# A change to a kernel

A Trainium2 kernel in Tile for eight cores. Each change is traced through the code before it is run; then its result is given, and at the end why.

## The inputs

From the reference program:

~~~python
D_MODEL = 1024
BATCH = 1
SEQ = 256
DEPTH = 1
D_MIX = D_MODEL
ATTN_HEADS = 8
HEAD_DIM = 64
D_ATTN = ATTN_HEADS * HEAD_DIM
CONV_GROUPS = 8
D_CONV = D_MIX - D_ATTN
CONV_WIDTH = 3
IDX_HEADS = 8
IDX_DIM = 64
MAX_TOPK = 256
Q_BLOCK = 128
PEER_HEADS = 8
PEER_KEYS = 128
PEER_EXPERTS = PEER_KEYS * PEER_KEYS
PEER_HALF = 128
PEER_QDIM = 2 * PEER_HALF
PEER_TOPK = 16
EPS = 1e-6
SPLITS = [D_ATTN, D_ATTN, D_ATTN, D_CONV, D_CONV, D_CONV, IDX_HEADS * IDX_DIM, IDX_DIM, IDX_HEADS]
D_IN = sum(SPLITS)
kernel_name = "hybrid_dsa_shortconv_peer_block"
_drawn_inputs = setup_float32
def setup_float32(seed: int = 0) -> dict:
    key = jax.random.key(0)
    ks = jax.random.split(key, 20)
    f32 = jnp.float32
    nrm = lambda k, shape, s: jax.random.normal(k, shape, f32) * s
    return {
        "x": nrm(ks[0], (BATCH, SEQ, D_MODEL), 1.0),
        "c": nrm(ks[1], (BATCH, D_MODEL), 1.0),
        "norm1_w": 1.0 + nrm(ks[2], (D_MODEL,), 0.02),
        "norm2_w": 1.0 + nrm(ks[3], (D_MODEL,), 0.02),
        "w_ada": nrm(ks[4], (D_MODEL, 6 * D_MODEL), D_MODEL ** -0.5),
        "b_ada": nrm(ks[5], (6 * D_MODEL,), 0.02),
        "w_in": nrm(ks[6], (D_MODEL, D_IN), D_MODEL ** -0.5),
        "q_norm_w": 1.0 + nrm(ks[7], (HEAD_DIM,), 0.02),
        "k_norm_w": 1.0 + nrm(ks[8], (HEAD_DIM,), 0.02),
        "conv_w": nrm(ks[9], (CONV_WIDTH, D_CONV), CONV_WIDTH ** -0.5),
        "conv_b": nrm(ks[10], (D_CONV,), 0.01),
        "attn_out_norm_w": 1.0 + nrm(ks[11], (D_ATTN,), 0.02),
        "conv_out_norm_w": 1.0 + nrm(ks[12], (D_CONV,), 0.02),
        "w_out": nrm(ks[13], (D_MIX, D_MODEL), D_MIX ** -0.5),
        "peer_wq": nrm(ks[14], (D_MODEL, PEER_HEADS * PEER_QDIM), D_MODEL ** -0.5),
        "peer_subkeys": nrm(ks[15], (PEER_HEADS, 2, PEER_KEYS, PEER_HALF), PEER_HALF ** -0.5),
        "peer_u": nrm(ks[16], (PEER_EXPERTS, D_MODEL), D_MODEL ** -0.5),
        "peer_v": nrm(ks[17], (PEER_EXPERTS, D_MODEL), PEER_HEADS ** -0.5),
    }
def setup_float32(seed=0):
    import zlib
    import numpy as np
    out = dict(_drawn_inputs(seed))
    spreads = {}
    factors = {'norm2_w': 10.736,
     'q_norm_w': 8.0,
     'k_norm_w': 8.0,
     'conv_b': 8.0,
     'attn_out_norm_w': 12.183,
     'conv_out_norm_w': 13.36}
    for name, (base, spread) in spreads.items():
        noise = np.random.default_rng([zlib.crc32(name.encode()), seed]).standard_normal(out[name].shape)
        drawn = base * np.exp(spread * noise) if base else spread * noise
        out[name] = __import__('jax').numpy.asarray(drawn.astype(out[name].dtype))
    for name, factor in factors.items():
        out[name] = (out[name] * factor).astype(out[name].dtype)
    return out
def setup_inputs():
    return {k: jnp.asarray(v).astype(jnp.bfloat16) for k, v in setup_float32(0).items()}
~~~

## The kernel

This version passes the check below. Parts that the changes do not touch are left out, as marked.

~~~python
import numpy as np
import concourse.bass as bass
from concourse import mybir
ALL = ("core_a", "core_b", "hbm")
BF = mybir.dt.bfloat16
F32 = mybir.dt.float32
OP = mybir.AluOpType
AF = mybir.ActivationFunctionType
AX = mybir.AxisListType
ET = mybir.EngineType
GROUPS = [list(range(8))]
EPS = 1e-6
NEG = -1e30
def input_shard_spec():
    return {
        "c": (None, ALL),
        "w_ada": (ALL, None),
        "conv_w": (None, ALL),
        "conv_b": (ALL,),
        "peer_subkeys": (ALL, None, None, None),
        "peer_u": (ALL, None),
        "peer_v": (ALL, None),
    }
def kernel(tc, ins, outs):
    with tc.manual_schedule(engines={ET.PE, ET.Activation, ET.DVE, ET.SP}):
        body(tc, ins, outs)
def body(tc, ins, outs):
    nc = tc.nc
    V, S, P, PE, SY = nc.vector, nc.scalar, nc.gpsimd, nc.tensor, nc.sync
    def bc(ap, axis, n):
        a = ap.unsqueeze(axis)
        shp = list(a.shape)
        shp[axis] = n
        return a.to_broadcast(shp)
    def gate(inst, dep):
        tc.add_manual_dep(
            inst.ins,
            dep.ins.name,
            mybir.DependencyInfo(mybir.DependencyClass.Sync, mybir.DependencyReason.DATA),
            reason="pace the loads",
        )
    def exchange(stream, outs_, moves, shared_ins=()):
        with tc.collective(
            replica_groups=GROUPS, shared_outs=outs_, shared_ins=list(shared_ins), sems=1, stream=stream
        ) as cc:
            (recv,) = cc.sems
            total = 0
            for o, i, kw in moves:
                total += cc.remote_dma_broadcast_einops(o, i, remote_sem=recv, **kw)
            extra = dict(acquire_for_writing=list(shared_ins)) if shared_ins else {}
            cc.wait_inc(recv, total, acquire=outs_, **extra)
# ... lines 52 to 57 left out
    ):
        pools = [sb]
        def t(shape, dt, name, tag=None):
            kw = {"tag": tag} if tag else {}
            return pools[-1].tile(shape, dt, name=name, **kw)
        early = tc.sbuf_pool(name="early", bufs=1)
        ep = early.__enter__()
        def te(shape, dt, name):
            return ep.tile(shape, dt, name=name)
        def mm_ps(name):
            return psm.tile([128, 512], F32, name=name, tag="mm")
        def ac_ps(name):
            return psv.tile([128, 512], F32, name=name, tag="acc")
        def tp_ps(name):
            return pst.tile([128, 1024], BF, name=name, tag="tp")
        c_sb = t([128, 1], BF, "c_sb")
        SY.dma_start(out=c_sb[:], in_=ins["c"][0, :].rearrange("(p o) -> p o", o=1))
        x_sb = te([128, 2, 1024], BF, "x_sb")
        for n in range(2):
            SY.dma_start(out=x_sb[:, n, :], in_=ins["x"][0][128 * n : 128 * n + 128, :])
        wada = te([128, 6144], BF, "wada")
        SY.dma_start(out=wada[:, 0:2048], in_=ins["w_ada"][:, 0:2048])
        vec = t([56, 128], BF, "vec")
        SY.dma_start(out=vec[0:48, :], in_=ins["b_ada"][:].rearrange("(k p) -> k p", p=128))
        SY.dma_start(out=vec[48:56, :], in_=ins["norm1_w"][:].rearrange("(k p) -> k p", p=128))
        pid = SY.partition_id()
        win = ins["w_in"]
        wt = te([128, 8, 520], BF, "wt")
        IQ, IK, Q, K, CC, CB, CX, VV, IW = 0, 64, 128, 192, 256, 320, 384, 448, 512
        def dyn_cols(dst, base, n):
            return SY.dma_start(
                out=wt[:, :, dst : dst + n],
                in_=win[:, bass.ds(pid * n + base, n)].rearrange("(k p) c -> p k c", p=128),
            )
        dyn_cols(IQ, 3072, 64)
        SY.dma_start(out=wt[:, :, IK : IK + 64], in_=win[:, 3584:3648].rearrange("(k p) c -> p k c", p=128))
        dyn_cols(IW, 3648, 1)
        d_q = dyn_cols(Q, 0, 64)
# ... lines 96 to 101 left out
        sk = t([128, 2, 128], BF, "sk")
        SY.dma_start(out=sk[:], in_=ins["peer_subkeys"][0].rearrange("h n m -> n h m"))
        SY.dma_start(out=wq[:], in_=ins["peer_wq"][:, bass.ds(pid * 256, 256)].rearrange("(k p) c -> p k c", p=128))
        causal = np.where(np.arange(256)[None, :] <= np.arange(256)[:, None], 0.0, NEG).astype(np.float32)
        table = np.full((8, 64, 128), NEG, np.float32)
        for r in range(8):
            table[r, 0:16] = causal[16 * r : 16 * r + 16, 0:128]
# ... lines 109 to 111 left out
        cneg = t([64, 128], F32, "cneg")
        SY.dma_start(out=cneg[:], in_=causal_d[bass.ds(pid * 64, 64), :])
        ve2 = t([21, 128], BF, "ve2")
        V.memset(ve2[:], 0.0)
        SY.dma_start(out=ve2[0:8, :], in_=ins["norm2_w"][:].rearrange("(k p) -> k p", p=128))
        SY.dma_start(out=ve2[8:12, :], in_=ins["attn_out_norm_w"][:].rearrange("(k p) -> k p", p=128))
        SY.dma_start(out=ve2[12:16, :], in_=ins["conv_out_norm_w"][:].rearrange("(k p) -> k p", p=128))
        SY.dma_start(out=ve2[16:19, 0:64], in_=ins["conv_w"][:, :])
        SY.dma_start(out=ve2[19:20, 0:64], in_=ins["conv_b"][:].rearrange("(o p) -> o p", o=1))
        SY.dma_start(out=ve2[20:21, 0:64], in_=ins["q_norm_w"][:].rearrange("(o p) -> o p", o=1))
        SY.dma_start(out=ve2[20:21, 64:128], in_=ins["k_norm_w"][:].rearrange("(o p) -> o p", o=1))
        x_own = t([32, 1024], BF, "x_own")
        for q in range(2):
            SY.dma_start(out=x_own[16 * q : 16 * q + 16, :], in_=ins["x"][0][bass.ds(pid * 16 + 128 * q, 16), :])
        d_w2 = SY.dma_start(out=wada[:, 2048:6144], in_=ins["w_ada"][:, 2048:6144])
        wo = sb.tile([128, 8, 1024], BF, name="wo", tag="wo")
        SY.dma_start(out=wo[:, 4:6, :], in_=ins["w_out"][512:768, :].rearrange("(k p) d -> p k d", p=128))
        d_wo = SY.dma_start(out=wo[:, 6:8, :], in_=ins["w_out"][768:1024, :].rearrange("(k p) d -> p k d", p=128))
        SY.dma_start(out=wo[:, 0:4, :], in_=ins["w_out"][0:512, :].rearrange("(k p) d -> p k d", p=128))
        v_sb = t([128, 16, 1024], BF, "v_sb")
        u_sb = [urp.tile([128, 4, 1024], BF, name=f"u_sb{g}", tag="u") for g in range(4)]
        def load_u(g):
            return SY.dma_start(
                out=u_sb[g][:],
                in_=ins["peer_u"][512 * g : 512 * g + 512, :].rearrange("(i j) d -> j i d", j=128),
            )
        d_u = [load_u(g) for g in range(4)]
        d_v = [
            SY.dma_start(
                out=v_sb[:, 4 * g : 4 * g + 4, :],
                in_=ins["peer_v"][512 * g : 512 * g + 512, :].rearrange("(i j) d -> j i d", j=128),
            )
            for g in range(4)
        ]
        h2 = t([128, 8, 2, 8, 16], BF, "h2")
        xr = t([128, 8, 33], F32, "xr")
# ... lines 148 to 150 left out
        idf = t([128, 128], F32, "idf")
        P.memset(idf[:], 0.0)
        P.affine_select(
            out=idf[:], in_=idf[:], compare_op=OP.not_equal, fill=1.0, base=0, pattern=[[-1, 128]], channel_multiplier=1
        )
        qa = t([128, 1280], BF, "qa")
        qb = t([64, 1280], BF, "qb")
        V.memset(qa[:], 0.0)
        V.memset(qb[:], 0.0)
        mneg = t([64, 256], BF, "mneg")
        V.memset(mneg[:], 0.0)
        zer = te([128, 256], BF, "zer")
        V.memset(zer[:], 0.0)
        eps_t = t([128, 1], F32, "eps_t")
        V.memset(eps_t[:], EPS)
        onesb = t([128, 128], BF, "onesb")
        V.memset(onesb[:], 1.0)
        blk64 = t([128, 128], F32, "blk64")
        V.memset(blk64[:], 0.0)
        V.memset(blk64[0:64, 0:64], 1.0 / 64)
        V.memset(blk64[64:128, 64:128], 1.0 / 64)
        up = te([64, 258], BF, "up")
        V.memset(up[:, 0:2], 0.0)
        sco = t([64, 128], F32, "sco")
        V.memset(sco[:], 0.0)
        def rsqrt(out, in_, scale):
            S.activation(out, in_, AF.Ln, bias=eps_t[0 : out.shape[0]], scale=scale)
            S.activation(out, out, AF.Exp, scale=-0.5)
        def warm(n):
            ps = ac_ps(f"warm{len(warmed)}")
            warmed.append(0)
            for _ in range(n):
                PE.matmul(ps[:, 0:256], lhsT=zer[:, 0:128], rhs=zer[:], start=True, stop=True)
        warmed = []
        idb = t([128, 128], BF, "idb")
        V.tensor_copy(idb[:], idf[:])
        th = t([128, 1], F32, "th")
        silu = t([128, 1], F32, "silu")
        shl = t([128, 2], BF, "shl")
        V.tensor_scalar(out=th[:], in0=c_sb[:], scalar1=-1.0, scalar2=80.0, op0=OP.mult, op1=OP.min)
        S.activation(th[:], th[:], AF.Exp)
        V.tensor_scalar_add(th[:], th[:], 1.0)
# ... lines 193 to 195 left out
        V.tensor_sub(shl[:, 1:2], silu[:], shl[:, 0:1])
        def mod_mm(b0, n, name):
            ps = ac_ps("modps" + name)
            for b in range(n):
                PE.matmul(
                    ps[:, 2 * b : 2 * b + 2], lhsT=wada[:, (b0 + b) * 128 : (b0 + b + 1) * 128], rhs=shl[:], start=True, stop=True
                )
            return ps
        def mod_send(ps, n, name, stream):
            part = t([128, n], F32, "modp" + name)
            last = V.tensor_reduce(
                out=part[:], in_=ps[:, 0 : 2 * n].rearrange("p (b two) -> p b two", two=2), axis=AX.X, op=OP.add
            )
            allp = t([128, 8, n], F32, "moda" + name)
            exchange(stream, [allp[:]], [(allp[:], part[:], dict(repeat="R p f -> S p R f"))])
            return allp, last
        def mod_sum(allp, b0, n, name):
            res = t([128, n], F32, "mod" + name)
            V.tensor_reduce(out=res[:], in_=allp[:].rearrange("p r b -> p b r"), axis=AX.X, op=OP.add)
            V.tensor_add(res[:], res[:], vT[:, b0 : b0 + n])
            return res
# ... lines 217 to 225 left out
        def diag(n):
            rsqrt(rr[:, n : n + 1], ss[:, n : n + 1], 1.0 / 1024)
            V.tensor_scalar_mul(dg[:, n, 0, :], idf[:], rr[:, n : n + 1])
            V.scalar_tensor_tensor(
                out=dg[:, n, 1, :], in0=idf[:], scalar=rr[:, n : n + 1], in1=dg[:, n, 0, :], op0=OP.mult, op1=OP.subtract
            )
# ... lines 232 to 250 left out
        V.scalar_tensor_tensor(out=a1[:], in0=mod1[:, 8:16], scalar=1.0, in1=vT[:, 48:56], op0=OP.add, op1=OP.mult)
# ... lines 252 to 256 left out
        iwp = pst.tile([128, 512], F32, name="iwp", tag="tp")
# ... lines 258 to 268 left out
        def dummy(n):
            for _ in range(n):
                PE.matmul(wps_[:, 0:256], lhsT=zer[:, 0:128], rhs=zer[:], start=True, stop=True)
        def h_low(k):
            PE.matmul(p1[:, 0:256], lhsT=wt[:, k, IQ : IQ + 128], rhs=hl[:, k, :], start=False, stop=(k == 7))
            dummy(1)
# ... lines 275 to 295 left out
        dummy(5)
        hi = te([128, 256], BF, "hi")
        lo = te([128, 256], BF, "lo")
        ikh = te([64, 256], BF, "ikh")
        ikl = te([64, 256], BF, "ikl")
        def bias_of(ps, m, name):
            b_ = t([m, 1], F32, name)
            V.tensor_reduce(out=b_[:], in_=ps[0:m, 256:258], axis=AX.X, op=OP.add)
            return b_
        b1 = bias_of(p1, 128, "b1")
        S.activation(hi[:], p1[:, 0:256], AF.Identity, bias=b1[:])
        V.scalar_tensor_tensor(out=lo[:], in0=p1[:, 0:256], scalar=b1[:], in1=hi[:], op0=OP.add, op1=OP.subtract)
        S.copy(ikh[:], hi[64:128, :])
        V.tensor_copy(ikl[:], lo[64:128, :])
# ... lines 310 to 312 left out
        def proj_pass(ps, col, m, src, start, stop):
            w = 258 if src is hh else 256
            for k in range(8):
                PE.matmul(
                    ps[0:m, 0:w], lhsT=wt[:, k, col : col + m], rhs=src[:, k, :], start=(start and k == 0), stop=(stop and k == 7)
                )
        scs = te([128, 384], F32, "scs")
        prods = ((hi, ikh), (lo, ikh), (hi, ikl))
        for n in range(2):
# ... lines 322 to 328 left out
            V.tensor_scalar(
                out=scs[:, off : off + w], in0=scp[:, 0:w], scalar1=0.0, scalar2=iw[:, n : n + 1], op0=OP.max, op1=OP.mult
            )
        rsum = dict(reduce="R (S p) f -> S p f", op=OP.add)
        exchange(
            "score",
            [sco[:]],
            [
                (sco[0:16, :], scs[:, 0:128], rsum),
                (sco[16:32, :], scs[:, 128:256], rsum),
                (sco[48:64, :], scs[:, 256:384], rsum),
            ],
            shared_ins=[scs[:]],
        )
        rep = t([64, 4, 32], BF, "rep")
        for a in range(2):
            rep_last = V.tensor_copy(rep[32 * a : 32 * a + 32], bc(idb[32 * a : 32 * a + 32, 32 * a : 32 * a + 32], 1, 4))
        gate(d_w2, rep_last)
        p2 = mm_ps("p2")
        proj_pass(p2, Q, 128, hh, True, False)
        proj_pass(p2, Q, 128, hl, False, True)
        b2 = bias_of(p2, 128, "b2")
        v2ps = tp_ps("v2ps")
        PE.transpose(v2ps[:, 0:21], ve2[:], idb[0:21, 0:21])
        vB = t([128, 21], F32, "vB")
        sqq = te([128, 256], F32, "sqq")
        qkb = te([128, 256], F32, "qkb")
        sq_last = S.activation(sqq[:], p2[:, 0:256], AF.Square, bias=b2[:])
        S.activation(qkb[:], p2[:, 0:256], AF.Identity, bias=b2[:])
        p3 = ac_ps("p3")
        proj_pass(p3, CC, 128, hh, True, True)
        msq = mm_ps("msq")
        PE.matmul(msq[:, 0:256], lhsT=blk64[:], rhs=sqq[:], start=True, stop=True)
        p4 = ac_ps("p4")
        proj_pass(p4, CX, 64, hh, True, True)
        vp = mm_ps("vp")
        for n in range(2):
            for e in range(2):
                for k in range(8):
                    PE.matmul(
                        vp[:, 64 * n : 64 * n + 64],
                        lhsT=hh[:, k, 128 * n : 128 * n + 128] if e == 0 else hh[:, k, 256:257].to_broadcast([128, 128]),
                        rhs=wt[:, k, VV : VV + 64],
                        start=(e == 0 and k == 0),
                        stop=(e == 1 and k == 7),
                    )
        xops = tp_ps("xops")
        for d in range(8):
            PE.transpose(xops[:, 32 * d : 32 * d + 32], x_own[:, 128 * d : 128 * d + 128], idb[0:32, 0:32])
        xo = t([128, 8, 32], F32, "xo")
        rn = te([128, 256], F32, "rn")
        qkn = te([128, 256], F32, "qkn")
        qkh = te([128, 256], BF, "qkh")
        qkl = te([128, 256], BF, "qkl")
        v_own = te([128, 2, 64], BF, "v_own")
        cc_sb = te([64, 256], F32, "cc_sb")
        cb_sb = te([64, 256], F32, "cb_sb")
        rsqrt(rn[:], msq[:, 0:256], 1.0)
        kall = t([128, 8, 256], BF, "kall")
        vall = t([128, 8, 128], BF, "vall")
        ycv = t([128, 9, 32], F32, "ycv")
        def qv(tile_):
            return tile_.rearrange("p (q s t) -> p q s t", q=2, s=8)
        a2a = dict(rearrange="R p q S t -> S p R q t")
        gath = dict(repeat="R p f -> S p R f")
        def qd(ap):
            return ap.rearrange("p r (q t) -> p r q t", q=2)
        def spread(ap):
            return ap.rearrange("p (r x) -> p r x", x=160)[:, :, 0:32].rearrange("p r (q t) -> p r q t", q=2)
        def send_qk():
            exchange(
                "qk",
                [kall[:], qa[:], qb[:]],
                [
                    (spread(qa[0:64]), qv(qkh[0:64, :]), a2a),
                    (spread(qa[64:128]), qv(qkh[0:64, :]), a2a),
                    (kall[0:64], qkh[64:128, :], gath),
                    (spread(qb[:]), qv(qkl[0:64, :]), a2a),
                    (kall[64:128], qkl[64:128, :], gath),
                ],
            )
        cps = mm_ps("cps")
        yc = te([64, 256], F32, "yc")
        bs = {}
        def step_qkn():
            bs[3] = b3 = bias_of(p3, 128, "b3")
            V.scalar_tensor_tensor(out=qkn[:], in0=qkb[:], scalar=vB[:, 20:21], in1=rn[:], op0=OP.mult, op1=OP.mult)
            S.activation(cc_sb[:], p3[0:64, 0:256], AF.Identity, bias=b3[0:64])
            S.copy(qkh[:], qkn[:])
            S.activation(cb_sb[:], p3[64:128, 0:256], AF.Identity, bias=b3[64:128])
            S.copy(v_own[:].rearrange("p n c -> p (n c)"), vp[:, 0:128])
            S.copy(xo[:], xops[:, 0:256].rearrange("p (d t) -> p d t", d=8))
        def step_qkl():
            V.tensor_sub(qkl[:], qkn[:], qkh[:])
            send_qk()
        def step_up():
            b4 = bias_of(p4, 64, "b4")
            V.scalar_tensor_tensor(out=up[:, 2:258], in0=p4[0:64, 0:256], scalar=b4[:], in1=cc_sb[:], op0=OP.add, op1=OP.mult)
            for j in range(3):
                PE.matmul(cps[0:64, 0:256], lhsT=dw[:, j, :], rhs=up[:, j : j + 256], start=(j == 0), stop=(j == 2))
            wq_transposes()
        def step_yc():
            yc_last = V.scalar_tensor_tensor(
                out=yc[:], in0=cps[0:64, 0:256], scalar=vB[0:64, 19:20], in1=cb_sb[:], op0=OP.add, op1=OP.mult
            )
            exchange(
                "vc",
                [vall[:], ycv[:]],
                [
                    (qd(ycv[0:64, 1:9]), qv(yc[:]), a2a),
                    (qd(ycv[64:128, 0:8]), qv(yc[:]), a2a),
                    (vall[:], v_own[:].rearrange("p n c -> p (n c)"), gath),
                ],
            )
            gate(d_wo, yc_last)
        skT = t([128, 2, 128], BF, "skT")
        wqT = [sb.tile([128, 1024], BF, name=f"wqT{h}", tag=f"lr{h}") for h in range(2)]
        skp = tp_ps("skp")
        for h in range(2):
            PE.transpose(skp[:, 128 * h : 128 * h + 128], sk[:, h, :], idb[:])
        def wq_transposes():
            S.copy(skT[:], skp[:, 0:256].rearrange("p (h n) -> p h n", h=2))
            for h in range(2):
                wp_ = tp_ps(f"wqp{h}")
                for k in range(8):
                    PE.transpose(wp_[:, 128 * k : 128 * k + 128], wq[:, k, 128 * h : 128 * h + 128], idb[:])
                S.copy(wqT[h][:], wp_[:])
        wqk = t([128, 8, 256], BF, "wqk")
        def wqk_block(k2):
            ps = mm_ps(f"wqkp{k2}")
            for kk in range(2):
                k = 2 * k2 + kk
                for h in range(2):
                    PE.matmul(
                        ps[:, 256 * kk + 128 * h : 256 * kk + 128 * h + 128],
                        lhsT=wqT[h][:, 128 * k : 128 * k + 128],
                        rhs=skT[:, h, :],
                        start=True,
                        stop=True,
                    )
            S.copy(wqk[:, 2 * k2 : 2 * k2 + 2, :], ps[:].rearrange("p (k n) -> p k n", k=2))
        sc = te([64, 128], F32, "sc")
        m8 = te([64, 64], F32, "m8")
        scw = te([64, 2, 128], F32, "scw")
        V.tensor_copy(vB[:], v2ps[:, 0:21])
        V.tensor_scalar_mul(vB[0:64, 20:21], vB[0:64, 20:21], 0.125)
        dw = te([64, 3, 64], BF, "dw")
        for j in range(3):
            V.tensor_scalar_mul(dw[:, j, :], idf[0:64, 0:64], vB[0:64, 16 + j : 17 + j])
        V.tensor_add(sc[:], sco[:], cneg[:])
        cur = sc[:]
        for r in range(8):
            V.max(out=m8[:, 8 * r : 8 * r + 8], in_=cur)
            if r < 7:
                nxt = scw[:, r % 2, :]
                V.match_replace(out=nxt, in_to_replace=m8[:, 8 * r : 8 * r + 8], in_values=cur, imm_value=-3e38)
                cur = nxt
            if r == 2:
                step_qkn()
            if r == 3:
                step_up()
            if r == 4:
                step_qkl()
            if r == 5:
                step_yc()
                m2ps = mod_mm(16, 32, "2")
            if r == 6:
                m2all, _ = mod_send(m2ps, 32, "2", "mod2")
        mb = t([32, 64], F32, "mb")
        mc = t([32, 64], F32, "mc")
        tm = t([32, 1], F32, "tm")
        tau = t([64, 1], F32, "tau")
        V.tensor_copy(mb[:], m8[32:64, :])
        V.tensor_tensor(out=mc[:], in0=m8[0:32, :], in1=mb[:, ::-1], op=OP.max)
        V.tensor_reduce(out=tm[:], in_=mc[:], axis=AX.X, op=OP.min)
        for a in range(2):
            V.tensor_scalar_max(tau[32 * a : 32 * a + 32], tm[:], -1e29)
        for a in range(2):
            asl = slice(32 * a, 32 * a + 32)
            V.tensor_scalar(
                out=mneg[asl, 128 * a : 128 * a + 128], in0=sc[asl], scalar1=tau[asl], scalar2=NEG, op0=OP.is_lt, op1=OP.mult
            )
        lg = [ac_ps(f"lg{h}") for h in range(2)]
        for h in range(8):
            a, g = h // 4, h % 4
            w = slice(160 * h - 32 * g, 160 * h - 32 * g + 128)
            PE.matmul(lg[a][:, 0:256], lhsT=qa[:, w], rhs=kall[:, h, :], start=(g == 0), stop=False, skip_group_check=True)
        for h in range(8):
            a, g = h // 4, h % 4
            w = slice(160 * h - 32 * g, 160 * h - 32 * g + 128)
            PE.matmul(lg[a][:, 0:256], lhsT=qb[:, w], rhs=kall[0:64, h, :], start=False, stop=False, skip_group_check=True)
        def out_sums(sq, name):
            ps = mm_ps("os" + name)
            for m in range(4):
                PE.matmul(ps[:, 0:32], lhsT=onesb[:], rhs=sq[:, m, :], start=(m == 0), stop=(m == 3))
            return ps
        def out_proj(yw, k0, name):
            ps = mm_ps("op" + name)
            for d in range(8):
                for m in range(4):
                    PE.matmul(
                        ps[:, 32 * d : 32 * d + 32],
                        lhsT=wo[:, k0 + m, 128 * d : 128 * d + 128],
                        rhs=yw[:, m, :],
                        start=(m == 0),
                        stop=(m == 3),
                    )
            return ps
        ycs = ycv[:, 1:9, :].rearrange("p (m two) t -> p m two t", two=2)[:, :, 0, :]
        ywc = t([128, 4, 32], BF, "ywc")
        V.tensor_tensor(out=ywc[:], in0=ycs, in1=bc(vB[:, 12:16], 2, 32), op=OP.mult)
        sqc = t([128, 4, 32], BF, "sqc")
        S.activation(sqc[:], ycs, AF.Square)
        early.__exit__(None, None, None)
        late = tc.sbuf_pool(name="late", bufs=1, reuse_waits="tile")
        lp = late.__enter__()
        pools.append(lp)
        uT = t([128, 8, 2048], BF, "uT")
        def u_block(i, eng):
            up_ = tp_ps(f"ups{i}")
            for k in range(8):
                PE.transpose(up_[:, 128 * k : 128 * k + 128], u_sb[i // 4][:, i % 4, 128 * k : 128 * k + 128], idb[:])
            dst = uT[:, :, 128 * i : 128 * i + 128]
            src = up_[:].rearrange("p (k e) -> p k e", k=8)
            if eng is S:
                S.copy(dst, src)
            else:
                V.tensor_copy(dst, src)
        nmx = t([128, 2], F32, "nmx")
        pr = t([128, 2, 256], BF, "pr")
        zz = t([128, 2], F32, "zz")
        for h in range(2):
            PE.matmul(
                lg[h][:, 0:256],
                lhsT=rep[:].rearrange("p g t -> p (g t)"),
                rhs=mneg[:],
                start=False,
                stop=True,
                skip_group_check=True,
            )
            V.tensor_reduce(out=nmx[:, h : h + 1], in_=lg[h][:, 0:256], axis=AX.X, op=OP.max, negate=True)
            S.activation(pr[:, h, :], lg[h][:, 0:256], AF.Exp, bias=nmx[:, h : h + 1], accum_out=zz[:, h : h + 1])
        pt = t([128, 4, 128], BF, "pt")
        for h in range(2):
            V.reciprocal(zz[:, h : h + 1], zz[:, h : h + 1])
            V.tensor_scalar_mul(pr[:, h, :], pr[:, h, :], zz[:, h : h + 1])
            ptp = tp_ps(f"ptp{h}")
            for s in range(2):
                PE.transpose(ptp[:, 128 * s : 128 * s + 128], pr[:, h, 128 * s : 128 * s + 128], idb[:])
            S.copy(pt[:, 2 * h : 2 * h + 2], ptp[:, 0:256].rearrange("p (a b) -> p a b", a=2))
        osc = out_sums(sqc, "c")
        opc = out_proj(ywc, 4, "c")
        mod2 = mod_sum(m2all, 16, 32, "2")
        g1b = bc(mod2[:, 0:8], 2, 32)
        def rg_mul(r_, name):
            rg = t([128, 8, 32], F32, "rg" + name)
            V.tensor_tensor(out=rg[:], in0=g1b, in1=bc(r_[:], 1, 8), op=OP.mult)
            return rg
        def op_mul(ps, rg, name):
            s_ = t([128, 8, 32], F32, "ops" + name)
            V.tensor_tensor(out=s_[:], in0=ps[:, 0:256].rearrange("p (d t) -> p d t", d=8), in1=rg[:], op=OP.mult)
            return s_
        ywa = t([128, 4, 32], BF, "ywa")
        sqa = t([128, 4, 32], BF, "sqa")
        for a in range(2):
            yps = ac_ps(f"yps{a}")
            for h in range(4 * a, 4 * a + 4):
                hp = 64 * (h % 2)
                hc = 32 * (h // 2 - 2 * a)
                for s in range(2):
                    PE.matmul(
                        yps[hp : hp + 64, hc : hc + 32],
                        lhsT=vall[:, h, 64 * s : 64 * s + 64],
                        rhs=pt[:, 2 * a + s, 32 * (h % 4) : 32 * (h % 4) + 32],
                        start=(s == 0),
                        stop=(s == 1),
                        tile_position=(0, hp),
                    )
            ypv = yps[:, 0:64].rearrange("p (m t) -> p m t", m=2)
            S.activation(sqa[:, 2 * a : 2 * a + 2], ypv, AF.Square)
            V.tensor_tensor(
                out=ywa[:, 2 * a : 2 * a + 2], in0=ypv, in1=bc(vB[:, 8 + 2 * a : 10 + 2 * a], 2, 32), op=OP.mult
            )
        rc = t([128, 32], F32, "rc")
        rsqrt(rc[:], osc[:, 0:32], 1.0 / 512)
        rgc = rg_mul(rc, "c")
        oc = op_mul(opc, rgc, "c")
        osa = out_sums(sqa, "a")
        opa = out_proj(ywa, 0, "a")
        ra = t([128, 32], F32, "ra")
        rsqrt(ra[:], osa[:, 0:32], 1.0 / 512)
        rga = rg_mul(ra, "a")
        x1c = t([128, 8, 32], F32, "x1c")
        V.tensor_tensor(out=x1c[:], in0=xo[:], in1=oc[:], op=OP.add)
        oa = op_mul(opa, rga, "a")
        xg = t([128, 8, 33], F32, "xg")
        x1 = xg[:, :, 0:32]
        V.tensor_tensor(out=x1, in0=oa[:], in1=x1c[:], op=OP.add)
        a2 = t([128, 8], F32, "a2")
        V.scalar_tensor_tensor(out=a2[:], in0=mod2[:, 16:24], scalar=1.0, in1=vB[:, 0:8], op0=OP.add, op1=OP.mult)
        sq2 = t([128, 8, 32], BF, "sq2")
        S.activation(sq2[:], x1, AF.Square)
        ps2 = mm_ps("ps2")
        for d in range(8):
            PE.matmul(ps2[:, 0:32], lhsT=onesb[:], rhs=sq2[:, d, :], start=(d == 0), stop=(d == 7))
        x1a = t([128, 8, 32], F32, "x1a", tag="x1a")
        V.tensor_tensor(out=x1a[:], in0=x1, in1=bc(a2[:], 2, 32), op=OP.mult)
        r2 = t([128, 32], F32, "r2")
        rsqrt(r2[:], ps2[:, 0:32], 1.0 / 1024)
        V.tensor_copy(xg[:, :, 32], mod2[:, 24:32])
        V.tensor_tensor(out=x1a[:], in0=x1a[:], in1=bc(r2[:], 1, 8), op=OP.mult)
        h2o = t([128, 256], BF, "h2o")
        h2_last = V.tensor_tensor(
            out=h2o[:].rearrange("p (d t) -> p d t", d=8), in0=x1a[:], in1=bc(mod2[:, 8:16], 2, 32), op=OP.add
        )
        exchange(
            "h2",
            [h2[:]],
            [
                (h2[:, :, q], h2o[:].rearrange("p (k q t) -> p k q t", k=8, q=2)[:, :, q], dict(repeat="R p k t -> S p k R t"))
                for q in range(2)
            ],
        )
        gate(d_u[2], h2_last)
        exchange("x1", [xr[:]], [(xr[:], xg[:], dict(rearrange="R p S f -> S p R f"))])
        h2v = h2[:].rearrange("p k q r t -> p k q (r t)")
        for k2 in range(4):
            wqk_block(k2)
        for i in range(5):
            u_block(i, S if i % 2 else V)
        wrb = urp.tile([128, 2, 8, 256], BF, name="wrb", tag="u")
        wr = [wrb[:, q] for q in range(2)]
        tailb = urp.tile([128, 4096], BF, name="tailb", tag="u")
        miscb = urp.tile([128, 4096], BF, name="miscb", tag="u")
        wxb = urp.tile([128, 2, 2048], BF, name="wxb", tag="u")
        sps = []
        for q in range(2):
            ps = mm_ps(f"sp{q}")
            for k in range(8):
                PE.matmul(ps[:, 0:256], lhsT=h2v[:, k, q], rhs=wqk[:, k, :], start=(k == 0), stop=(k == 7))
            sps.append(ps)
        gw = sb.tile([128, 2, 16, 256], BF, name="gw", tag="wo")
# ... lines 671 to 677 left out
        def a_mm(b):
            ps = ac_ps(f"ap{b}") if b in (4, 5) else mm_ps(f"ap{b}")
            for e in range(2):
                i = 2 * b + e
                for k in range(8):
                    PE.matmul(
                        ps[:, 256 * e : 256 * e + 256],
                        lhsT=uT[:, k, 128 * i : 128 * i + 128],
                        rhs=h2v[:, k].rearrange("p q t -> p (q t)"),
                        start=(k == 0),
                        stop=(k == 7),
                    )
            aps[b] = ps
        def a_gelu(b):
            S.activation(gt[:, 2 * b : 2 * b + 2, :], aps[b][:].rearrange("p (i t) -> p i t", i=2), AF.Gelu_apprx_tanh)
        def route(q, fill):
# ... lines 694 to 696 left out
            for h in range(2):
                V.max(out=st[:, h, 0:8], in_=s[:, h, :])
            for h in range(2):
                V.match_replace(out=tmp[:, h, :], in_to_replace=st[:, h, 0:8], in_values=s[:, h, :], imm_value=-3e38)
# ... lines 701 to 712 left out
            def one_hot(E, r, h):
                dst = rsrc[:, r, :] if h == 0 else lsrc[:, 4 + r, :]
                E.tensor_scalar(
                    out=dst, in0=s[:, h, :], scalar1=st[:, h, r : r + 1], scalar2=e8[:, h, r : r + 1], op0=OP.is_equal, op1=OP.mult
                )
# ... lines 718 to 740 left out
            tn = t([128, 1], F32, f"tn{q}")
            V.scalar_tensor_tensor(out=tn[:], in0=am[:], scalar=-5e-7, in1=v16[:, 15:16], op0=OP.mult, op1=OP.add)
            one_hot(V, 2, 1)
            th8 = t([128, 2, 4], F32, f"th8{q}")
            V.tensor_scalar(out=th8[:], in0=st[:, :, 0:4], scalar1=-1.0, scalar2=tn[:], op0=OP.mult, op1=OP.add)
            one_hot(V, 3, 1)
            e1z = t([128, 128], BF, f"e1z{q}")
            e0r = t([128, 128], BF, f"e0r{q}")
            e0z = t([128, 128], BF, f"e0z{q}")
            V.scalar_tensor_tensor(out=e0r[:], in0=s[:, 0, :], scalar=st[:, 0, 3:4], in1=ed[:, 0, :], op0=OP.is_lt, op1=OP.mult)
            V.reciprocal(zs[:], zs[:])
            V.tensor_scalar_mul(e1z[:], ed[:, 1, :], zs[:])
            V.tensor_scalar_mul(e0z[:], e0r[:], zs[:])
            for r in range(4):
                V.scalar_tensor_tensor(
                    out=lsrc[:, r, :], in0=s[:, 1, :], scalar=th8[:, 0, r : r + 1], in1=e1z[:], op0=OP.is_ge, op1=OP.mult
                )
                last = V.scalar_tensor_tensor(
                    out=rsrc[:, 4 + r, :], in0=s[:, 0, :], scalar=th8[:, 1, r : r + 1], in1=e0z[:], op0=OP.is_ge, op1=OP.mult
                )
            sl = slice(64 * q, 64 * q + 64)
            pat = dict(rearrange="R (S p) k j -> S (R k) p j")
            exchange(f"lr{q}", [lt[sl], rt[sl]], [(lt[sl], lsrc[:], pat), (rt[sl], rsrc[:], pat)])
            return last
        wxs = [None, None]
        def w_mm(q, b, eng):
            sl = slice(64 * q, 64 * q + 64)
            if b == 0:
                wxs[q] = wxb[:, q].rearrange("p (s i e) -> p s i e", s=8, i=16)
            wps = mm_ps(f"wps{q}_{b}")
            for e in range(4):
                PE.matmul(
                    wps[:, 128 * e : 128 * e + 128], lhsT=lt[sl, 4 * b + e, :], rhs=rt[sl, 4 * b + e, :], start=True, stop=True
                )
            src = wps[:].rearrange("j (e s i) -> j s i e", e=4, s=8)
            dst = wxs[q][:, :, :, 4 * b : 4 * b + 4]
            if eng is V:
                V.tensor_copy(dst, src)
            else:
                S.copy(dst, src)
        def w_send(q):
            exchange(
                f"wx{q}",
                [wr[q]],
                [(wr[q], wxs[q].rearrange("j s i e -> j s (i e)"), dict(rearrange="R j S f -> S j R f"))],
            )
        def fill0():
            a_mm(0)
            u_block(5, S)
        last0 = route(0, fill0)
        gate(d_v[1], last0)
        a_mm(1)
        u_block(6, S)
        u_block(7, S)
        a_mm(2)
        u_block(8, S)
        def fill1():
            u_block(9, S)
            a_mm(3)
        route(1, fill1)
        u_block(10, S)
        u_block(11, S)
        a_gelu(0)
        a_gelu(1)
        a_mm(4)
        u_block(12, S)
        u_block(13, V)
        a_gelu(2)
        a_gelu(3)
        a_mm(5)
        u_block(14, S)
        u_block(15, V)
        a_gelu(4)
        for b in range(4):
            w_mm(0, b, S if b % 2 == 0 else V)
        w_send(0)
        a_gelu(5)
# ... lines 818 to 830 left out
        for q in range(2):
            PE.transpose(xsp[:, 128 * q : 128 * q + 128], x1n[:, q, :], idf[:])
        PE.matmul(xsp[:, 256:384], lhsT=g2c[:], rhs=idf[:], start=True, stop=True)
        g2b = t([128, 128], F32, "g2b")
        S.copy(x1s[:], xsp[:, 0:256].rearrange("p (q d) -> p q d", q=2))
        S.copy(g2b[:], xsp[:, 256:384])
        accs = {}
        def gate_mul(q):
            wg = gw[:, 1, :, 128 * q : 128 * q + 128]
            wrv = wr[q].rearrange("j r (i e) -> j i r e", i=16)
            gtv = gt[:, :, 128 * q : 128 * q + 128].rearrange("j i (r e) -> j i r e", r=8)
            wgv = wg.rearrange("j i (r e) -> j i r e", r=8)
            for b in range(4):
                isl = slice(4 * b, 4 * b + 4)
                V.tensor_tensor(out=wgv[:, isl], in0=wrv[:, isl], in1=gtv[:, isl], op=OP.mult)
        def v_mm(q, half):
            wg = gw[:, 1, :, 128 * q : 128 * q + 128]
            acc = ac_ps(f"acc{q}_{half}")
            for i in range(16):
                rhs = v_sb[:, i, :].rearrange("p (s h f) -> p h s f", s=8, h=2)[:, half]
                PE.matmul(acc[:].rearrange("p (s f) -> p s f", s=8), lhsT=wg[:, i, :], rhs=rhs, start=(i == 0), stop=(i == 15))
            accs[q, half] = acc
        outf = [tailb[:, 1024 * q : 1024 * q + 1024].rearrange("p (r h d) -> p r h d", r=8, h=2) for q in range(2)]
        def v_out(q, half):
            poff = 512 * (2 * q + half)
            part = miscb[:, poff : poff + 512].rearrange("p (s f) -> p s f", s=8)
            acc = accs[q, half][:].rearrange("p (s f) -> p s f", s=8)
            S.copy(part[:, 0:4], acc[:, 0:4])
            V.tensor_copy(part[:, 4:8], acc[:, 4:8])
            off = 2048 + 512 * (2 * q + half)
            prs = tailb[:, off : off + 512].rearrange("p (r d) -> p r d", r=8)
            exchange(f"out{q}{half}", [prs], [(prs, part, dict(rearrange="R p S f -> S p R f"))])
            return prs
# ... lines 864 to 878 left out
        def store(q):
            SY.dma_start(
                out=outs[0][0, 128 * q : 128 * q + 128, :], in_=outf[q].rearrange("p r h d -> p (r h d)")
            )
# ... lines 883 to 903 left out
~~~

## The check

Each version is built for the chip and then run in the instruction-level simulator with its race detector on. The run must end, and the outputs must be finite and agree with the reference within bounds. A version can fail by a data race, a semaphore race, a deadlock, NaN or inf, wrong values, a read of memory that it has not written, or a refusal by the build. The simulator fills memory that was never written with NaN and refuses most reads of bytes that still belong to an earlier tile. Tile gives a tile its slot at its first write; tiles of one tag take their slots in the order in which the code first writes them, while other ready work may be reordered; a deadlock over slots is found when the kernel is built.

## Change 1, to the kernel above

~~~diff
--- before.py
+++ after.py
@@ -120,10 +120,11 @@
         SY.dma_start(out=ve2[19:20, 0:64], in_=ins["conv_b"][:].rearrange("(o p) -> o p", o=1))
         SY.dma_start(out=ve2[20:21, 0:64], in_=ins["q_norm_w"][:].rearrange("(o p) -> o p", o=1))
         SY.dma_start(out=ve2[20:21, 64:128], in_=ins["k_norm_w"][:].rearrange("(o p) -> o p", o=1))
+        SY.dma_start(out=wada[:, 2048:3840], in_=ins["w_ada"][:, 2048:3840])
         x_own = t([32, 1024], BF, "x_own")
         for q in range(2):
             SY.dma_start(out=x_own[16 * q : 16 * q + 16, :], in_=ins["x"][0][bass.ds(pid * 16 + 128 * q, 16), :])
-        d_w2 = SY.dma_start(out=wada[:, 2048:6144], in_=ins["w_ada"][:, 2048:6144])
+        d_w2 = SY.dma_start(out=wada[:, 3840:6144], in_=ins["w_ada"][:, 3840:6144])
         wo = sb.tile([128, 8, 1024], BF, name="wo", tag="wo")
         SY.dma_start(out=wo[:, 4:6, :], in_=ins["w_out"][512:768, :].rearrange("(k p) d -> p k d", p=128))
         d_wo = SY.dma_start(out=wo[:, 6:8, :], in_=ins["w_out"][768:1024, :].rearrange("(k p) d -> p k d", p=128))
@@ -132,10 +133,10 @@
         u_sb = [urp.tile([128, 4, 1024], BF, name=f"u_sb{g}", tag="u") for g in range(4)]
         def load_u(g):
             return SY.dma_start(
-                out=u_sb[g][:],
-                in_=ins["peer_u"][512 * g : 512 * g + 512, :].rearrange("(i j) d -> j i d", j=128),
-            )
-        d_u = [load_u(g) for g in range(4)]
+                out=u_sb[g // 2][:, 2 * (g % 2) : 2 * (g % 2) + 2],
+                in_=ins["peer_u"][256 * g : 256 * g + 256, :].rearrange("(i j) d -> j i d", j=128),
+            )
+        d_u = [load_u(g) for g in range(8)]
         d_v = [
             SY.dma_start(
                 out=v_sb[:, 4 * g : 4 * g + 4, :],
@@ -157,8 +158,7 @@
         qb = t([64, 1280], BF, "qb")
         V.memset(qa[:], 0.0)
         V.memset(qb[:], 0.0)
-        mneg = t([64, 256], BF, "mneg")
-        V.memset(mneg[:], 0.0)
+        mneg = t([64, 128], BF, "mneg")
         zer = te([128, 256], BF, "zer")
         V.memset(zer[:], 0.0)
         eps_t = t([128, 1], F32, "eps_t")
@@ -409,28 +409,31 @@
             )
         cps = mm_ps("cps")
         yc = te([64, 256], F32, "yc")
+        cy_sb = te([64, 256], F32, "cy_sb")
         bs = {}
+        cx_sb = te([64, 256], F32, "cx_sb")
+        def step_b3():
+            bs[3] = bias_of(p3, 128, "b3")
+            S.activation(cc_sb[:], p3[0:64, 0:256], AF.Identity, bias=bs[3][0:64])
         def step_qkn():
-            bs[3] = b3 = bias_of(p3, 128, "b3")
             V.scalar_tensor_tensor(out=qkn[:], in0=qkb[:], scalar=vB[:, 20:21], in1=rn[:], op0=OP.mult, op1=OP.mult)
-            S.activation(cc_sb[:], p3[0:64, 0:256], AF.Identity, bias=b3[0:64])
+            b4 = bias_of(p4, 64, "b4")
             S.copy(qkh[:], qkn[:])
-            S.activation(cb_sb[:], p3[64:128, 0:256], AF.Identity, bias=b3[64:128])
+            S.activation(cx_sb[:], p4[0:64, 0:256], AF.Identity, bias=b4[:])
+            P.tensor_mul(up[:, 2:258], cx_sb[:], cc_sb[:])
             S.copy(v_own[:].rearrange("p n c -> p (n c)"), vp[:, 0:128])
+            S.activation(cb_sb[:], p3[64:128, 0:256], AF.Identity, bias=bs[3][64:128])
             S.copy(xo[:], xops[:, 0:256].rearrange("p (d t) -> p d t", d=8))
         def step_qkl():
             V.tensor_sub(qkl[:], qkn[:], qkh[:])
             send_qk()
         def step_up():
-            b4 = bias_of(p4, 64, "b4")
-            V.scalar_tensor_tensor(out=up[:, 2:258], in0=p4[0:64, 0:256], scalar=b4[:], in1=cc_sb[:], op0=OP.add, op1=OP.mult)
             for j in range(3):
                 PE.matmul(cps[0:64, 0:256], lhsT=dw[:, j, :], rhs=up[:, j : j + 256], start=(j == 0), stop=(j == 2))
+            S.activation(cy_sb[:], cps[0:64, 0:256], AF.Identity, bias=vB[0:64, 19:20])
             wq_transposes()
         def step_yc():
-            yc_last = V.scalar_tensor_tensor(
-                out=yc[:], in0=cps[0:64, 0:256], scalar=vB[0:64, 19:20], in1=cb_sb[:], op0=OP.add, op1=OP.mult
-            )
+            yc_last = P.tensor_mul(yc[:], cy_sb[:], cb_sb[:])
             exchange(
                 "vc",
                 [vall[:], ycv[:]],
@@ -483,31 +486,26 @@
                 nxt = scw[:, r % 2, :]
                 V.match_replace(out=nxt, in_to_replace=m8[:, 8 * r : 8 * r + 8], in_values=cur, imm_value=-3e38)
                 cur = nxt
+            if r == 1:
+                step_b3()
             if r == 2:
                 step_qkn()
+                m2ps = mod_mm(16, 32, "2")
+                step_up()
             if r == 3:
-                step_up()
+                step_qkl()
             if r == 4:
-                step_qkl()
+                m2all, _ = mod_send(m2ps, 32, "2", "mod2")
             if r == 5:
                 step_yc()
-                m2ps = mod_mm(16, 32, "2")
-            if r == 6:
-                m2all, _ = mod_send(m2ps, 32, "2", "mod2")
-        mb = t([32, 64], F32, "mb")
-        mc = t([32, 64], F32, "mc")
-        tm = t([32, 1], F32, "tm")
+        mb = t([64, 64], F32, "mb")
+        mc = t([64, 64], F32, "mc")
         tau = t([64, 1], F32, "tau")
-        V.tensor_copy(mb[:], m8[32:64, :])
-        V.tensor_tensor(out=mc[:], in0=m8[0:32, :], in1=mb[:, ::-1], op=OP.max)
-        V.tensor_reduce(out=tm[:], in_=mc[:], axis=AX.X, op=OP.min)
         for a in range(2):
-            V.tensor_scalar_max(tau[32 * a : 32 * a + 32], tm[:], -1e29)
-        for a in range(2):
-            asl = slice(32 * a, 32 * a + 32)
-            V.tensor_scalar(
-                out=mneg[asl, 128 * a : 128 * a + 128], in0=sc[asl], scalar1=tau[asl], scalar2=NEG, op0=OP.is_lt, op1=OP.mult
-            )
+            V.tensor_copy(mb[32 * a : 32 * a + 32], m8[32 - 32 * a : 64 - 32 * a, :])
+        V.scalar_tensor_tensor(out=mc[:], in0=m8[:], scalar=-1e29, in1=mb[:, ::-1], op0=OP.max, op1=OP.max)
+        V.tensor_reduce(out=tau[:], in_=mc[:], axis=AX.X, op=OP.min)
+        V.tensor_scalar(out=mneg[:], in0=sc[:], scalar1=tau[:], scalar2=NEG, op0=OP.is_lt, op1=OP.mult)
         lg = [ac_ps(f"lg{h}") for h in range(2)]
         for h in range(8):
             a, g = h // 4, h % 4
@@ -544,8 +542,8 @@
         lp = late.__enter__()
         pools.append(lp)
         uT = t([128, 8, 2048], BF, "uT")
-        def u_block(i, eng):
-            up_ = tp_ps(f"ups{i}")
+        def u_block(i, eng, ps=None):
+            up_ = psv.tile([128, 1024], BF, name=f"ups{i}", tag="acc") if ps is ac_ps else tp_ps(f"ups{i}")
             for k in range(8):
                 PE.transpose(up_[:, 128 * k : 128 * k + 128], u_sb[i // 4][:, i % 4, 128 * k : 128 * k + 128], idb[:])
             dst = uT[:, :, 128 * i : 128 * i + 128]
@@ -554,20 +552,29 @@
                 S.copy(dst, src)
             else:
                 V.tensor_copy(dst, src)
+        mod2 = mod_sum(m2all, 16, 32, "2")
+        g1b = bc(mod2[:, 0:8], 2, 32)
+        a2 = t([128, 8], F32, "a2")
+        V.scalar_tensor_tensor(out=a2[:], in0=mod2[:, 16:24], scalar=1.0, in1=vB[:, 0:8], op0=OP.add, op1=OP.mult)
         nmx = t([128, 2], F32, "nmx")
         pr = t([128, 2, 256], BF, "pr")
         zz = t([128, 2], F32, "zz")
         for h in range(2):
-            PE.matmul(
-                lg[h][:, 0:256],
-                lhsT=rep[:].rearrange("p g t -> p (g t)"),
-                rhs=mneg[:],
-                start=False,
-                stop=True,
-                skip_group_check=True,
-            )
+            for a in range(2):
+                PE.matmul(
+                    lg[h][:, 128 * a : 128 * a + 128],
+                    lhsT=rep[32 * a : 32 * a + 32].rearrange("p g t -> p (g t)"),
+                    rhs=mneg[32 * a : 32 * a + 32],
+                    start=False,
+                    stop=True,
+                    skip_group_check=True,
+                )
             V.tensor_reduce(out=nmx[:, h : h + 1], in_=lg[h][:, 0:256], axis=AX.X, op=OP.max, negate=True)
             S.activation(pr[:, h, :], lg[h][:, 0:256], AF.Exp, bias=nmx[:, h : h + 1], accum_out=zz[:, h : h + 1])
+        osc = out_sums(sqc, "c")
+        opc = out_proj(ywc, 4, "c")
+        rc = t([128, 32], F32, "rc")
+        rsqrt(rc[:], osc[:, 0:32], 1.0 / 512)
         pt = t([128, 4, 128], BF, "pt")
         for h in range(2):
             V.reciprocal(zz[:, h : h + 1], zz[:, h : h + 1])
@@ -576,10 +583,6 @@
             for s in range(2):
                 PE.transpose(ptp[:, 128 * s : 128 * s + 128], pr[:, h, 128 * s : 128 * s + 128], idb[:])
             S.copy(pt[:, 2 * h : 2 * h + 2], ptp[:, 0:256].rearrange("p (a b) -> p a b", a=2))
-        osc = out_sums(sqc, "c")
-        opc = out_proj(ywc, 4, "c")
-        mod2 = mod_sum(m2all, 16, 32, "2")
-        g1b = bc(mod2[:, 0:8], 2, 32)
         def rg_mul(r_, name):
             rg = t([128, 8, 32], F32, "rg" + name)
             V.tensor_tensor(out=rg[:], in0=g1b, in1=bc(r_[:], 1, 8), op=OP.mult)
@@ -588,6 +591,8 @@
             s_ = t([128, 8, 32], F32, "ops" + name)
             V.tensor_tensor(out=s_[:], in0=ps[:, 0:256].rearrange("p (d t) -> p d t", d=8), in1=rg[:], op=OP.mult)
             return s_
+        rgc = rg_mul(rc, "c")
+        oc = op_mul(opc, rgc, "c")
         ywa = t([128, 4, 32], BF, "ywa")
         sqa = t([128, 4, 32], BF, "sqa")
         for a in range(2):
@@ -609,10 +614,6 @@
             V.tensor_tensor(
                 out=ywa[:, 2 * a : 2 * a + 2], in0=ypv, in1=bc(vB[:, 8 + 2 * a : 10 + 2 * a], 2, 32), op=OP.mult
             )
-        rc = t([128, 32], F32, "rc")
-        rsqrt(rc[:], osc[:, 0:32], 1.0 / 512)
-        rgc = rg_mul(rc, "c")
-        oc = op_mul(opc, rgc, "c")
         osa = out_sums(sqa, "a")
         opa = out_proj(ywa, 0, "a")
         ra = t([128, 32], F32, "ra")
@@ -621,11 +622,11 @@
         x1c = t([128, 8, 32], F32, "x1c")
         V.tensor_tensor(out=x1c[:], in0=xo[:], in1=oc[:], op=OP.add)
         oa = op_mul(opa, rga, "a")
+        wqk_block(0)
+        wqk_block(1)
         xg = t([128, 8, 33], F32, "xg")
         x1 = xg[:, :, 0:32]
         V.tensor_tensor(out=x1, in0=oa[:], in1=x1c[:], op=OP.add)
-        a2 = t([128, 8], F32, "a2")
-        V.scalar_tensor_tensor(out=a2[:], in0=mod2[:, 16:24], scalar=1.0, in1=vB[:, 0:8], op0=OP.add, op1=OP.mult)
         sq2 = t([128, 8, 32], BF, "sq2")
         S.activation(sq2[:], x1, AF.Square)
         ps2 = mm_ps("ps2")
@@ -649,13 +650,13 @@
                 for q in range(2)
             ],
         )
-        gate(d_u[2], h2_last)
+        gate(d_u[3], h2_last)
         exchange("x1", [xr[:]], [(xr[:], xg[:], dict(rearrange="R p S f -> S p R f"))])
         h2v = h2[:].rearrange("p k q r t -> p k q (r t)")
-        for k2 in range(4):
+        for k2 in range(2, 4):
             wqk_block(k2)
-        for i in range(5):
-            u_block(i, S if i % 2 else V)
+        for i in range(6):
+            u_block(i, S if i % 2 else V, ac_ps if i % 2 else tp_ps)
         wrb = urp.tile([128, 2, 8, 256], BF, name="wrb", tag="u")
         wr = [wrb[:, q] for q in range(2)]
         tailb = urp.tile([128, 4096], BF, name="tailb", tag="u")
@@ -786,7 +787,6 @@
             )
         def fill0():
             a_mm(0)
-            u_block(5, S)
         last0 = route(0, fill0)
         gate(d_v[1], last0)
         a_mm(1)
~~~

### Trace

1. The hunks in diff order.
- `w_ada`: columns 2048:3840 load ungated, and `d_w2` covers 3840:6144.
- `load_u`: eight half-tile loads into the four `u_sb` tiles.
- `mneg`: [64,256] becomes [64,128], and its memset goes.
- Steps: `cx_sb` and `cy_sb` are added in SBUF, `step_b3` is split out, and two multiplies move to `P`. `mod_mm`, `step_up`, `step_qkl` and `mod_send` come earlier in the loop.
- Threshold: `mb` and `mc` grow to 64 partitions, and `tm` goes.
- `u_block`: an optional tile of tag `acc`.
- Mask matmul: one K=64 matmul per `h` becomes two K=32 matmuls into column halves of `lg[h]`.
- `mod2`, `a2`, `osc`, `opc`, `rc`, `rgc`, `oc` and two `wqk_block` calls move earlier.
- The gate moves to `d_u[3]`; `u_block(5)` leaves `fill0` for a loop of six.

2. Do the split loads cover the same bytes? 2048:3840 and 3840:6144 meet, and 3840 is 30*128. For `load_u`, g=0 fills `u_sb[0][:,0:2]` from rows 0:256. g=3 fills `u_sb[1][:,2:4]` from rows 768:1024, which are blocks 6 and 7. g=7 fills `u_sb[3][:,2:4]` from rows 1792:2048. `u_block(i)` reads `u_sb[i // 4][:, i % 4]`, so block 2g+k is found where it was written. The mapping holds.

3. Can the gate on `d_u[3]` make a cycle? `d_u[3]` waits for `h2_last`, and SP holds the later loads behind it. `h2_last` needs `wo`, the mod2 sums and the attention results; the loads of `wo` stand before `d_u`. Blocks 0 to 5 use `d_u[0..2]`, which are ahead of the gate, and `u_block(6)` comes after `route(0)`, past `h2_last`. No cycle. The gate `gate(d_wo, yc_last)` now names a `P` instruction; `yc` needs `cps`, `dw`, `up` and `cb_sb`, none of which comes from `wo`.

4. Are the `P` operands legal? `P.tensor_mul(up[:, 2:258], cx_sb[:], cc_sb[:])` and `P.tensor_mul(yc[:], cy_sb[:], cb_sb[:])` have SBUF operands only, all on partitions 0 to 63. The PSUM values pass through `S.activation` first. `cc_sb` is written in `step_b3` at r=1, `cx_sb` just before the multiply at r=2, `cy_sb` after the three conv matmuls, and `cb_sb` in `step_qkn`. `up[:,0:2]` keeps its memset. The conv is relu-free: `cps + vB[19]`, then times `cb_sb`, as before. Legal, with every byte written first.

5. Do the moved loop steps starve a PSUM slot? Tag `acc`: p3, p4, then `modps2`, then `lg0` and `lg1`. The last reads of p3 (`cb_sb`) and p4 (`cx_sb`) are in `step_qkn`, before `mod_mm` at r=2. `mod_send` at r=4 reads `modps2` before the `lg` matmuls. `mod_mm` needs `wada` up to 6144, and `d_w2` waits only on `rep_last`, before the loop. Tag `tp`: `xops` is read in `step_qkn`, ahead of `wqp0`. Tag `mm`: `osc` is read by the rsqrt and `opc` by the earlier `op_mul`; then `osa`, `opa`, `wqkp0` and `wqkp1` follow, with `opa` read by `oa` before the wqk blocks. In each case the reader precedes the next claimant on the queues.

6. Is the threshold the same? a=0 copies `m8[32:64]` to `mb[0:32]`, and a=1 copies `m8[0:32]` to `mb[32:64]`. `mc` is max(m8, -1e29, reversed mb) over the pairs (i, 63-i), so both halves hold the same set, and the minimum is the old `tm` clamped at -1e29. Both tensor inputs start at partition 0. The result lands in all 64 rows of `tau`. `mneg[:]` is then written over all 64 by 128, so the missing memset leaves no unwritten byte.

7. Is the mask addition still right in value? For a=0, `rep[0:32]` is identity 0:32 repeated four times, and `mneg[0:32]` goes to columns 0:128; a=1 takes rows 32:64 to columns 128:256. The old matmul contributed the same values, with zeros elsewhere. `start=False` adds, as the earlier groups set the bits. The values are right if the two writes are ordered.

8. What orders those two writes? For h=0, a=0 reads partitions 0 to 31, row group 0. a=1 reads partitions 32 to 63, row group 1. Both write `lg[0]`, one tile of one 2 KiB bank, on all 128 partitions, hence all four quadrants, 128 fp32 columns each. The Trainium skill's TensorE page states that the row tile follows the operand's start partition and that matmuls in distinct row groups run concurrently, starting about 4 ns apart. The next question is whether that meets a rule of PSUM.

9. The Trainium skill's PSUM page states that different row tiles cannot access one PSUM bank at the same time, that software must keep them apart, and that two TensorE writes from different row tiles of one tiling mode into one bank and quadrant raise a collision at four or more columns. Here there are 128 columns. Disjoint columns do not help, since the rule is by bank and quadrant.

10. Does a line between them give a wait? The inner loop issues a=0 then a=1 directly, with no instruction between and no dependent read. Both are on TensorE, so the scheduler gives them queue order only, and queue order is not enough across row tiles of one tiling mode in one bank and quadrant. The old single K=64 matmul occupied row groups 0 and 1 together and had no partner. The preceding `qb` matmuls use rows 0 to 63, overlapping a=0's row group, so that pair is not the same hazard; the pair a=0, a=1 is. The same happens for h=1 in `lg[1]`.

11. Remaining places. `u_block` with `ac_ps` makes [128,1024] bf16, 2 KiB, the size of the other `acc` tiles. Blocks 1, 3 and 5 use it after `yps`, and each is evacuated in the block itself. `wxb` still takes a `u` slot after blocks 0 to 3. Moving `mod2` ahead only makes V wait for an exchange sent at r=4. `cx_sb` and `cy_sb` add 2 KiB per partition to the early pool; the total cannot be formed. Parts of `route` are left out, and nothing here rests on them.

12. Weighing. Loads, slots, thresholds and Pool operands close. The one open access is the pair of K=32 matmuls from row groups 0 and 1 into `lg[h]`, unordered on every core. The forecast is a PSUM bank conflict between them, reached at the mask addition; the doubt left is whether the checker treats the two row tiles as concurrent.

Verdict before the run: it fails with a data race (chance of passing: 27 in 100).

### Result

The version failed with a data race.

~~~text
concourse.bass_interp.WorkerRaceCondition: Worker process crashed during simulation: 4 (exit code 1), 5 (exit code 1), 7 (exit code 1), 8 (exit code 1)
Worker 4 raised bass_rust.PsumBankConflict: PSUM bank conflict (core 3): PE WRITE(lg0_699) and the earlier PE WRITE(lg0_699) both use PSUM bank 6, partitions 0-31, and nothing orders them: the earlier instruction is PE instruction #593 and engine PE is only synchronized with PE instructions through #527. PSUM collision: two Tensor Engine matmuls from different row tiles (stationary operands at SBUF partitions 0 and 32, tiling mode 32x128) write the same PSUM bank quadrant (partitions 0-127 and 0-127) without ordering. The PE array runs different row tiles of one tiling mode concurrently; on tr [cut]
Prior Instruction I-734 :  PE Matmult wait:S[DVE_88]>=79 out=[dt.float32@lg0_699_set:[[512, 128], [1, 128]]] in=[dt.bfloat16@mneg_190_set:[[128, 32], [1, 128]], dt.bfloat16@rep_455_set:[[128, 32], [1, 128]]] start_tensor_calc=False stop_tensor_calc=True tile_size=(32, 128) tile_position=(0, 0) ldweights=False  layer=timed_kernel
Current Instruction I-735 :  PE Matmult out=[dt.float32@lg0_699_set+128:[[512, 128], [1, 128]]] in=[dt.bfloat16@mneg_190_set+4096:[[128, 32], [1, 128]], dt.bfloat16@rep_455_set+4096:[[128, 32], [1, 128]]] start_tensor_calc=False stop_tensor_calc=True tile_size=(32, 128) tile_position=(32, 0) ldweights=False  update:S[PE_88]+=18 layer=timed_kernel
Prior Instruction Traceback:
File "kernel.py", line 26, in kernel
body(tc, ins, outs)
File "kernel.py", line 564, in body
PE.matmul(
~~~

## Trying a fix

Steps 8 to 10 found it: I-734 at `tile_position=(0, 0)` and I-735 at `(32, 0)` are the a=0 and a=1 mask matmuls into `lg0`, bank 6. PE #593 is the earlier one, synchronized only through #527. Both need one row tile.

~~~diff
--- before.py
+++ after.py
@@ -341,7 +341,8 @@
             shared_ins=[scs[:]],
         )
-        rep = t([64, 4, 32], BF, "rep")
+        rep = t([64, 2, 4, 32], BF, "rep")
+        V.memset(rep[:], 0.0)
         for a in range(2):
-            rep_last = V.tensor_copy(rep[32 * a : 32 * a + 32], bc(idb[32 * a : 32 * a + 32, 32 * a : 32 * a + 32], 1, 4))
+            rep_last = V.tensor_copy(rep[32 * a : 32 * a + 32, a], bc(idb[32 * a : 32 * a + 32, 32 * a : 32 * a + 32], 1, 4))
         gate(d_w2, rep_last)
         p2 = mm_ps("p2")
@@ -564,6 +565,6 @@
                 PE.matmul(
                     lg[h][:, 128 * a : 128 * a + 128],
-                    lhsT=rep[32 * a : 32 * a + 32].rearrange("p g t -> p (g t)"),
-                    rhs=mneg[32 * a : 32 * a + 32],
+                    lhsT=rep[:, a].rearrange("p g t -> p (g t)"),
+                    rhs=mneg[:],
                     start=False,
                     stop=True,
~~~

Both mask matmuls now read partitions 0 to 63, one row tile, so queue order suffices. Zeros in the other half of `rep[:, a]` cancel the foreign rows of `mneg`, which are 0 or the finite `NEG`, so the sums stay. `rep` grows by 256 bytes per partition, what `mneg` gave up. The doubt is a later fault that the crash hid, among the moved steps or the `acc` tiles of `u_block`. Chance of passing: 80 in 100.

The patched version passed the check.

The run confirms that two mask matmuls over the same 64 partitions pass the check; the patched version was not run on a chip. The patch cures the fault for both `lg` tiles and keeps the `mneg` of 128 columns. It gives up the 32-row contraction: each matmul now contracts over 64 rows, half of them zeros, and a memset stands before `rep_last`, which gates `d_w2`. No other printed place needs mending.

## Why change 1 failed

The deciding rule is in the Trainium skill's PSUM page: TensorE writes from different row tiles of one tiling mode must not meet in one bank and quadrant without ordering. Before the change, one matmul per `h` over 64 partitions wrote both column halves, so no second row tile existed. The rule is one of the chip, not only of the checker: the page measured error 1004 for such writes at four or more fp32 columns, and here there are 128. This kernel on a chip: not run.

The trace in hindsight. The forecast was right. Steps 8 to 10 decided it, and they hold. The result settles the doubt in step 12 whether the checker treats the two row tiles as concurrent. In step 4 the "relu-free" remark decides nothing. Step 11 left the early pool total unformed; the patched version builds and passes with both added tiles in it.

To carry over. When two matmuls use different row tiles of one tiling mode, as the pieces of one matmul split along its contraction can, check whether they write the same PSUM bank and quadrant with nothing ordering them: disjoint columns and TensorE queue order do not keep them apart.
